# Gated delta-rule and softmax attention layers with per-layer embedding gates

A Trainium2 kernel in Tile, and a series of changes to it. Each change is traced through the code, then its result is given.

The kernel runs two layers over 512 tokens of width 1024, with activations kept transposed as eight [128, 512] tiles. For the large projections, weights and activations are split into high and low float32r parts, and TensorE sums three products per k tile; its outputs take PSUM tags `mm` and `aux`, four slots each. The first layer joins a chunked gated delta rule with position-biased attention, the second uses forget-gated attention, and each ends in a per-layer embedding gate. Most SBUF intermediates share tag `t2` with 66 slots, each slot returning when all accesses of its tile are done. The final loop works by 128-token rows and halves of 512 columns, with gate weights preloaded in `gw`, and the semaphores are derived from the tile accesses.

## The inputs

The reference program's inputs, by name, type and shape:

~~~text
x: float32 [1, 512, 1024]
p: float32 [2, 1, 512, 256]
norm_g: float32 [2, 1024]
w_in_ab: float32 [1, 1024, 4104]
conv_w: float32 [1, 4, 1536]
a_log: float32 [1, 4]
dt_bias: float32 [1, 4]
gdn_norm_g: float32 [1, 128]
w_out_ab: float32 [1, 1024, 1024]
w_in_c: float32 [1, 1024, 4104]
forget_b: float32 [1, 8]
w_out_c: float32 [1, 1024, 1024]
ple_norm_g: float32 [2, 1024]
w_ple_gate: float32 [2, 1024, 1024]
w_ple_proj: float32 [2, 256, 1024]
final_g: float32 [1024]
~~~

## The kernel

This version passes the check below.

~~~python
import math
from contextlib import ExitStack
import concourse.bass as bass
import concourse.tile as tile
from concourse import mybir
from concourse.masks import make_identity
from concourse._compat import with_exitstack
F32 = mybir.dt.float32
F32R = mybir.dt.float32r
BF16 = mybir.dt.bfloat16
AF = mybir.ActivationFunctionType
ALU = mybir.AluOpType
AX = mybir.AxisListType
P = 128
S = 512
D = 1024
KT = D // P
NT = S // P
HD = 128
GH = 4
MH = 4
FH = 8
EPS = 1e-6
NEG = -1e30
SCALE = HD ** -0.5
@with_exitstack
def kernel_body(
    ctx: ExitStack, tc: tile.TileContext,
    x, p, norm_g, w_in_ab, conv_w, a_log, dt_bias, gdn_norm_g, w_out_ab,
    w_in_c, forget_b, w_out_c, ple_norm_g, w_ple_gate, w_ple_proj, final_g, out,
):
    nc = tc.nc
    V, A, G, T = nc.vector, nc.scalar, nc.gpsimd, nc.tensor
    const = ctx.enter_context(tc.tile_pool(name="const", bufs=1))
    wp = ctx.enter_context(tc.tile_pool(name="wp", bufs=1))
    gp = ctx.enter_context(tc.tile_pool(name="gp", bufs=1))
    sm = ctx.enter_context(tc.tile_pool(name="sm", bufs=1))
    dram = ctx.enter_context(tc.tile_pool(name="dram", bufs=1, space=bass.MemoryType.DRAM))
    psA = ctx.enter_context(tc.tile_pool(name="psA", bufs=4, space=bass.MemoryType.PSUM))
    psB = ctx.enter_context(tc.tile_pool(name="psB", bufs=4, space=bass.MemoryType.PSUM))
    uid = [0]
    def nm(s):
        uid[0] += 1
        return f"{s}_{uid[0]}"
    def t2(s, dt=F32, shape=(P, S)):
        return gp.tile(list(shape), dt, name=nm(s), tag="t2", bufs=66)
    def t4(s, dt=F32, shape=(P, 1024)):
        return gp.tile(list(shape), dt, name=nm(s), tag="t4", bufs=4)
    def mmps(s, shape=(P, S)):
        return psA.tile(list(shape), F32, name=nm(s), tag="mm")
    def auxps(s, shape=(P, S)):
        return psB.tile(list(shape), F32, name=nm(s), tag="aux")
    def small(s, shape, dt=F32):
        n = nm(s)
        return sm.tile(list(shape), dt, name=n, tag=n)
    def smallr(s, shape, bufs=3):
        return sm.tile(list(shape), F32, name=nm(s), tag=s, bufs=bufs)
        if dbg and name in dbg:
            nc.sync.dma_start(dbg[name], ap)
    ident = const.tile([P, P], F32, name="ident")
    make_identity(nc, ident)
    identb = const.tile([P, P], BF16, name="identb")
    V.tensor_copy(identb, ident)
    ones = const.tile([P, P], F32, name="ones")
    G.memset(ones, 1.0)
    zero = const.tile([P, P], F32, name="zero")
    G.memset(zero, 0.0)
    cmask = const.tile([P, P], F32, name="cmask")
    G.affine_select(out=cmask, in_=zero, pattern=[[-1, P]], compare_op=ALU.is_ge, fill=NEG,
                    base=0, channel_multiplier=1)
    cmaskb = const.tile([P, P], BF16, name="cmaskb")
    V.tensor_copy(cmaskb, cmask)
    gmask = const.tile([P, P], F32, name="gmask")
    G.affine_select(out=gmask, in_=zero, pattern=[[1, P]], compare_op=ALU.is_ge, fill=NEG,
                    base=0, channel_multiplier=-1)
    G.memset(gmask[0:64, 64:128], NEG)
    offm = const.tile([P, P], F32, name="offm")
    G.memset(offm, 0.0)
    G.memset(offm[32:64, 0:32], 1.0)
    G.memset(offm[96:128, 64:96], 1.0)
    reset = const.tile([P, S], F32, name="reset")
    G.memset(reset, 1.0)
    G.memset(reset.rearrange("p (c i) -> p c i", i=64)[:, :, 0:1], 0.0)
    xr = {}
    for hf in range(2):
        for t in range(NT):
            xr[t, hf] = t2("xr")
            nc.sync.dma_start(xr[t, hf], x[0, t * P:(t + 1) * P, hf * 512:(hf + 1) * 512])
    NV = 81
    vrow = small("vrow", [NV, P])
    nc.sync.dma_start(vrow[0:16], norm_g.rearrange("i (f q) -> (i f) q", q=P))
    nc.sync.dma_start(vrow[16:32], ple_norm_g.rearrange("i (f q) -> (i f) q", q=P))
    nc.sync.dma_start(vrow[32:33], gdn_norm_g)
    nc.sync.dma_start(vrow[33:81], conv_w[0].rearrange("k (f q) -> (k f) q", q=P))
    gate_raw = {}
    for nme, w, c0 in (("ab", w_in_ab[0], 1536), ("f", w_in_c[0], 3072)):
        gate_raw[nme] = small("graw", [P, KT, 8])
        nc.sync.dma_start(gate_raw[nme], w[:, c0:c0 + 8].rearrange("(k q) c -> q k c", q=P))
    alog = small("alog", [32, 1])
    G.memset(alog, 0.0)
    nc.sync.dma_start(alog[0:4], a_log.rearrange("o h -> h o"))
    gbias = small("gbias", [P, 1])
    G.memset(gbias, 0.0)
    nc.sync.dma_start(gbias[0:4], dt_bias.rearrange("o h -> h o"))
    gsgn = small("gsgn", [P, 1])
    G.memset(gsgn, 1.0)
    G.memset(gsgn[64:128], -1.0)
    fbias = small("fbias", [32, 1])
    G.memset(fbias, 0.0)
    nc.sync.dma_start(fbias[0:8], forget_b.rearrange("o h -> h o"))
    vps = auxps("vps", (P, P))
    T.transpose(vps[:, 0:NV], vrow, ident[0:NV, 0:NV])
    vec = small("vec", [P, NV])
    V.tensor_copy(vec, vps[:, 0:NV])
    ng = lambda i, f: vec[:, i * 8 + f:i * 8 + f + 1]
    pg = lambda i, f: vec[:, 16 + i * 8 + f:16 + i * 8 + f + 1]
    gdng = vec[:, 32:33]
    cw = lambda k, f: vec[:, 33 + k * 12 + f:33 + k * 12 + f + 1]
    def split_act(src, scale, hi, lo):
        A.activation(hi, src, AF.Copy, scale=scale)
        V.scalar_tensor_tensor(out=lo, in0=src, scalar=scale, in1=hi.bitcast(F32),
                               op0=ALU.mult, op1=ALU.subtract)
    def wload(view, a, c):
        raw = wp.tile([P, a, c], F32, name=nm("raw"), tag="raw", bufs=2)
        nc.sync.dma_start(raw, view)
        return raw
    def wsplit(raw, a, c):
        hi = wp.tile([P, a, c], F32R, name=nm("whi"), tag="whi", bufs=3)
        lo = wp.tile([P, a, c], F32R, name=nm("wlo"), tag="wlo", bufs=3)
        A.activation(hi, raw, AF.Copy)
        G.tensor_tensor(out=lo, in0=raw, in1=hi.bitcast(F32), op=ALU.subtract)
        return hi, lo
    def wpair(w, c0):
        raw = wload(w[:, c0:c0 + 256].rearrange("(k q) c -> q k c", q=P), KT, 256)
        return [wsplit(raw[:, :, j * P:(j + 1) * P], KT, P) for j in range(2)]
    def unitT(w2, h):
        hi, lo = w2
        ps = mmps("u")
        for k in range(KT):
            hh, hl = h[k]
            T.matmul(ps, lhsT=hi[:, k, :], rhs=hh, start=(k == 0), stop=False)
            T.matmul(ps, lhsT=hi[:, k, :], rhs=hl, start=False, stop=False)
            T.matmul(ps, lhsT=lo[:, k, :], rhs=hh, start=False, stop=(k == KT - 1))
        return ps
    def rowsV(w, c0, h):
        pss = [mmps("vr") for _ in range(NT)]
        for kc in range(2):
            raw = wload(w[kc * 512:(kc + 1) * 512, c0:c0 + 512].rearrange("(k q) c -> q k c", q=P), 4, 512)
            for k2 in range(2):
                hi, lo = wsplit(raw[:, 2 * k2:2 * k2 + 2, :], 2, 512)
                for t in range(NT):
                    for j in range(2):
                        k = kc * 4 + k2 * 2 + j
                        hh, hl = (a[:, t * P:(t + 1) * P] for a in h[k])
                        T.matmul(pss[t], lhsT=hh, rhs=hi[:, j, :], start=(k == 0), stop=False)
                        T.matmul(pss[t], lhsT=hl, rhs=hi[:, j, :], start=False, stop=False)
                        T.matmul(pss[t], lhsT=hh, rhs=lo[:, j, :], start=False, stop=(k == KT - 1))
        return pss
    def newh(xs, gain):
        h = []
        for f in range(KT):
            hi, lo = t2("hhi", F32R), t2("hlo", F32R)
            split_act(xs[f], gain(f), hi, lo)
            h.append((hi, lo))
        return h
    def sumsq(xs):
        acc = None
        for f in range(KT):
            sq = t2("sq")
            A.activation(sq, xs[f], AF.Square)
            if acc is None:
                acc = sq
            else:
                G.tensor_add(sq, sq, acc)
                acc = sq
        return acc
    def rstd_of(dst, src, scale):
        V.tensor_scalar(out=dst, in0=src, scalar1=scale, scalar2=EPS, op0=ALU.mult, op1=ALU.add)
        A.activation(dst, dst, AF.Ln)
        A.activation(dst, dst, AF.Exp, scale=-0.5)
    def rstd_bc(xs):
        acc = sumsq(xs)
        ps = auxps("ssps")
        T.matmul(ps, lhsT=ones, rhs=acc, start=True, stop=True)
        r = t2("rstd")
        rstd_of(r, ps, 1.0 / D)
        return r
    def rstd_rows(r):
        ps = auxps("rrps", (P, NT, P))
        for t in range(NT):
            T.transpose(ps[:, t, :], r[:, t * P:(t + 1) * P], ident)
        rr = small("rrow", [P, NT])
        V.tensor_copy(rr, ps[:, :, 0])
        return rr
    def gate_unit(name, cols, h):
        st = t4("gst", F32R, (P, KT, P))
        V.tensor_copy(st, zero[:, None, :].to_broadcast([P, KT, P]))
        raw = gate_raw[name]
        for r0, c0, n in cols:
            A.activation(st[:, :, r0:r0 + n], raw[:, :, c0:c0 + n], AF.Copy)
            V.tensor_tensor(out=st[:, :, r0 + 32:r0 + 32 + n], in0=raw[:, :, c0:c0 + n],
                            in1=st[:, :, r0:r0 + n].bitcast(F32), op=ALU.subtract)
        ps = mmps("gate")
        for k in range(KT):
            T.matmul(ps, lhsT=st[:, k, :], rhs=h[k][0], start=(k == 0), stop=False)
            T.matmul(ps, lhsT=st[:, k, :], rhs=h[k][1], start=False, stop=(k == KT - 1))
        return ps
    def softplus(y, R):
        ab = t2("spa")
        A.activation(ab[R], y[R], AF.Abs)
        A.activation(ab[R], ab[R], AF.Exp, scale=-1.0)
        V.tensor_scalar(out=ab[R], in0=ab[R], scalar1=1.0, scalar2=None, op0=ALU.add)
        A.activation(ab[R], ab[R], AF.Ln)
        V.scalar_tensor_tensor(out=y[R], in0=y[R], scalar=0.0, in1=ab[R], op0=ALU.max, op1=ALU.add)
    def attention(qT, kT, vh, bias):
        mx, nmx, sums = smallr("mx", [P, NT]), smallr("nmx", [P, NT]), smallr("sums", [P, NT])
        pr = []
        for i in range(NT):
            n = (i + 1) * P
            ps = auxps("S")
            T.matmul(ps[:, 0:n], lhsT=qT[:, i * P:(i + 1) * P], rhs=kT[:, 0:n], start=True, stop=False)
            T.matmul(ps[:, i * P:n], lhsT=identb, rhs=cmaskb, start=False, stop=True)
            pt = t2("P")
            V.tensor_tensor_reduce(out=pt[:, 0:n], in0=ps[:, 0:n], in1=bias[:, 0:n], scale=1.0, scalar=0.0,
                                   op0=ALU.add, op1=ALU.max, accum_out=mx[:, i:i + 1])
            V.tensor_scalar(out=nmx[:, i:i + 1], in0=mx[:, i:i + 1], scalar1=-1.0, scalar2=None, op0=ALU.mult)
            A.activation(pt[:, 0:n], pt[:, 0:n], AF.Exp, bias=nmx[:, i:i + 1], accum_out=sums[:, i:i + 1])
            pr.append(pt)
        rs = smallr("rs", [P, NT])
        V.reciprocal(rs, sums)
        for i in range(NT):
            n = (i + 1) * P
            V.tensor_scalar(out=pr[i][:, 0:n], in0=pr[i][:, 0:n], scalar1=rs[:, i:i + 1], scalar2=None,
                            op0=ALU.mult)
        pts = []
        for j in range(NT):
            ps = auxps("PTp")
            for i in range(j, NT):
                T.transpose(ps[:, i * P:(i + 1) * P], pr[i][:, j * P:(j + 1) * P], ident)
            pt = t2("PT")
            A.activation(pt[:, j * P:S], ps[:, j * P:S], AF.Copy)
            pts.append(pt)
        ps = auxps("O")
        for j in range(NT):
            T.matmul(ps[:, j * P:S], lhsT=vh(j), rhs=pts[j][:, j * P:S], start=(j == 0), stop=(j == NT - 1))
        return ps
    def gated(oT, zps, rstd):
        zt = t2("z")
        V.tensor_tensor(out=zt, in0=zps, in1=rstd, op=ALU.mult)
        A.activation(zt, zt, AF.Silu)
        V.tensor_tensor(out=zt, in0=zt, in1=oT, op=ALU.mult)
        hi, lo = t2("yhi", F32R), t2("ylo", F32R)
        A.activation(hi, zt, AF.Copy)
        V.tensor_tensor(out=lo, in0=zt, in1=hi.bitcast(F32), op=ALU.subtract)
        return hi, lo
    def load_pT(i):
        rows = []
        for t in range(NT):
            r = smallr("prow", [P, 256], bufs=4)
            nc.sync.dma_start(r, p[i, 0, t * P:(t + 1) * P, :])
            rows.append(r)
        res = []
        for k in range(2):
            ps = auxps("pT")
            for t in range(NT):
                T.transpose(ps[:, t * P:(t + 1) * P], rows[t][:, k * P:(k + 1) * P], ident)
            hi, lo = t2("phi", F32R), t2("plo", F32R)
            A.activation(hi, ps, AF.Copy)
            V.tensor_tensor(out=lo, in0=ps, in1=hi.bitcast(F32), op=ALU.subtract)
            res.append((hi, lo))
        return res
    def ple_weights(i):
        res = []
        for c in range(2):
            raw = wp.tile([P, 2, 512], F32, name=nm("pw"), tag="raw", bufs=2)
            nc.sync.dma_start(raw, w_ple_proj[i, :, c * 512:(c + 1) * 512].rearrange("(k q) c -> q k c", q=P))
            hi, lo = [], []
            for k in range(2):
                a, b = t2("pwhi", F32R), t2("pwlo", F32R)
                A.activation(a, raw[:, k], AF.Copy)
                G.tensor_tensor(out=b, in0=raw[:, k], in1=a.bitcast(F32), op=ALU.subtract)
                hi.append(a)
                lo.append(b)
            res.append((hi, lo))
        return res
    xT = []
    h = []
    for f in range(KT):
        ps = auxps("xT")
        for t in range(NT):
            T.transpose(ps[:, t * P:(t + 1) * P], xr[t, f // 4][:, (f % 4) * P:(f % 4 + 1) * P], ident)
        xt = t2("x0")
        V.tensor_copy(xt, ps)
        xT.append(xt)
        hi, lo = t2("hhi", F32R), t2("hlo", F32R)
        split_act(xt, ng(0, f), hi, lo)
        h.append((hi, lo))
    rstd = rstd_bc(xT)
    gps = gate_unit("ab", [(0, 0, 4), (64, 4, 4)], h)
    gb = t2("gb")
    G.memset(gb, 0.0)
    tl = t2("tl")
    y = t2("gy")
    for r0 in (0, 64):
        A.activation(tl[r0:r0 + 32], gps[r0 + 32:r0 + 64], AF.Copy)
        V.tensor_tensor(out=y[r0:r0 + 32], in0=gps[r0:r0 + 32], in1=tl[r0:r0 + 32], op=ALU.add)
        V.tensor_tensor(out=y[r0:r0 + 32], in0=y[r0:r0 + 32], in1=rstd[r0:r0 + 32], op=ALU.mult)
        R = slice(r0, r0 + 32)
        V.tensor_scalar(out=y[R], in0=y[R], scalar1=gsgn[R], scalar2=gbias[R], op0=ALU.mult, op1=ALU.add)
        softplus(y, R)
    nea = small("nea", [32, 1])
    A.activation(nea, alog, AF.Exp)
    V.tensor_scalar(out=nea, in0=nea, scalar1=-1.0, scalar2=None, op0=ALU.mult)
    V.tensor_scalar(out=y[0:32], in0=y[0:32], scalar1=nea, scalar2=None, op0=ALU.mult)
    V.tensor_tensor_scan(out=gb[0:32], data0=reset[0:32], data1=y[0:32], initial=0.0, op0=ALU.mult, op1=ALU.add)
    A.activation(gb[64:96], y[64:96], AF.Exp, scale=-1.0)
    ps = auxps("gbT", (P, NT, P))
    for t in range(NT):
        T.transpose(ps[:, t, :], gb[:, t * P:(t + 1) * P], ident)
    Gp, bp = small("Gp", [P, GH, NT]), small("bp", [P, GH, NT])
    V.tensor_copy(Gp, ps[:, :, 0:4].rearrange("p t h -> p h t"))
    V.tensor_copy(bp, ps[:, :, 64:68].rearrange("p t h -> p h t"))
    gd = dram.tile([GH, S], F32, name="gd")
    nc.gpsimd.dma_start(gd, gb[0:4])
    Gb = []
    for hh in range(GH):
        b = t2("Gb")
        nc.gpsimd.dma_start(b, gd[hh:hh + 1, :].to_broadcast([P, S]))
        Gb.append(b)
    GL = small("GL", [P, GH, NT])
    decay, EG = [], []
    for hh in range(GH):
        for c in range(2):
            V.tensor_copy(GL[c * 64:(c + 1) * 64, hh, :],
                          Gb[hh].rearrange("p (t i) -> p t i", i=P)[c * 64:(c + 1) * 64, :, c * 64 + 63])
        d = t2("decay")
        for t in range(NT):
            V.scalar_tensor_tensor(out=d[:, t * P:(t + 1) * P], in0=Gb[hh][:, t * P:(t + 1) * P],
                                   scalar=Gp[:, hh, t:t + 1], in1=gmask, op0=ALU.subtract, op1=ALU.add)
        A.activation(d, d, AF.Exp)
        decay.append(d)
        A.activation(Gb[hh], Gb[hh], AF.Exp)
        EG.append(Gb[hh])
    eGL = small("eGL", [P, GH, 8])
    for hh in range(GH):
        V.tensor_copy(eGL[:, hh, :], EG[hh].rearrange("p (c i) -> p c i", i=64)[:, :, 63])
    eGp, eGLG = small("eGp", [P, GH, NT]), small("eGLG", [P, GH, NT])
    A.activation(eGp, Gp, AF.Exp)
    V.tensor_tensor(out=GL, in0=GL, in1=Gp, op=ALU.subtract)
    A.activation(eGLG, GL, AF.Exp)
    qkv = [None] * 12
    for f0 in (4, 0, 8, 6, 2, 10):
        ws = wpair(w_in_ab[0], f0 * P)
        for j in range(2):
            f = f0 + j
            ps = unitT(ws[j], h)
            u = t2("cu")
            V.tensor_tensor(out=u, in0=ps, in1=rstd, op=ALU.mult)
            acc = t2("cacc")
            V.tensor_scalar(out=acc, in0=u, scalar1=cw(3, f), scalar2=None, op0=ALU.mult)
            for tap in range(3):
                o = 3 - tap
                V.scalar_tensor_tensor(out=acc[:, o:], in0=u[:, 0:S - o], scalar=cw(tap, f), in1=acc[:, o:],
                                       op0=ALU.mult, op1=ALU.add)
            A.activation(acc, acc, AF.Silu)
            qkv[f] = acc
    qT, kT, vT = qkv[0:4], qkv[4:8], qkv[8:12]
    ssq, ssk = small("ssq", [P, GH, NT]), small("ssk", [P, GH, NT])
    krow, vrow_ = [], []
    for hh in range(GH):
        for src, dst, keep in ((qT, ssq, None), (kT, ssk, krow), (vT, None, vrow_)):
            ps = auxps("tr", (P, NT, P))
            for t in range(NT):
                T.transpose(ps[:, t, :], src[hh][:, t * P:(t + 1) * P], ident)
            if dst is not None:
                sq = t2("sqr", shape=(P, NT, P))
                A.activation(sq, ps, AF.Square)
                V.tensor_reduce(out=dst[:, hh, :], in_=sq, axis=AX.X, op=ALU.add)
            if keep is not None:
                r = t2("row", shape=(P, NT, P))
                V.tensor_copy(r, ps)
                keep.append(r)
    bR2, nbR2, Rinv = small("bR2", [P, GH, NT]), small("nbR2", [P, GH, NT]), small("Rinv", [P, GH, NT])
    V.tensor_scalar(out=ssk, in0=ssk, scalar1=EPS, scalar2=None, op0=ALU.add)
    V.reciprocal(bR2, ssk)
    V.tensor_tensor(out=bR2, in0=bR2, in1=bp, op=ALU.mult)
    V.tensor_scalar(out=nbR2, in0=bR2, scalar1=-1.0, scalar2=None, op0=ALU.mult)
    A.activation(Rinv, ssk, AF.Ln)
    A.activation(Rinv, Rinv, AF.Exp, scale=0.5)
    oeps = small("oeps", [P, GH, NT])
    V.tensor_scalar(out=oeps, in0=ssq, scalar1=EPS, scalar2=EPS * HD, op0=ALU.add, op1=ALU.mult)
    b3 = lambda a, hh: a[:, hh, :].unsqueeze(2).to_broadcast([P, NT, P])
    qk, kn = [], []
    kd = dram.tile([4, GH, NT, 32, 32], F32, name="kd")
    for hh in range(GH):
        a, b = t2("qk"), t2("kn")
        for t in range(NT):
            c = slice(t * P, (t + 1) * P)
            ps = auxps("kk", (P, 2, P))
            T.matmul(ps[:, 0, :], lhsT=kT[hh][:, c], rhs=kT[hh][:, c], start=True, stop=True)
            T.matmul(ps[:, 1, :], lhsT=kT[hh][:, c], rhs=qT[hh][:, c], start=True, stop=True)
            V.scalar_tensor_tensor(out=b[:, c], in0=ps[:, 0, :], scalar=bR2[:, hh, t:t + 1], in1=decay[hh][:, c],
                                   op0=ALU.mult, op1=ALU.mult)
            V.tensor_tensor(out=a[:, c], in0=ps[:, 1, :], in1=decay[hh][:, c], op=ALU.mult)
        qk.append(a)
        kn.append(b)
        for bl in range(4):
            nc.gpsimd.dma_start(kd[bl, hh].rearrange("t r c -> r t c"),
                                b.rearrange("p (t i) -> p t i", i=P)[bl * 32:(bl + 1) * 32, :, bl * 32:(bl + 1) * 32])
    NB = 64
    ub = t4("ub", shape=(NB, 32, 32))
    nc.gpsimd.dma_start(ub, kd.rearrange("b h t r c -> (b h t) r c"))
    vb = t4("vb", shape=(NB, 32, 32))
    V.tensor_copy(vb, zero[0:NB, 0:32].unsqueeze(1).to_broadcast([NB, 32, 32]))
    V.tensor_copy(vb.rearrange("p a b -> p (a b)")[:, 0:1024:33], ones[0:NB, 0:32])
    tmp = t4("tmpb", shape=(NB, 32, 32))
    for j in range(31, 0, -1):
        n = 32 - j
        tv = tmp.rearrange("p a b -> p (a b)")[:, 0:j * n].rearrange("p (a b) -> p a b", b=n)
        V.tensor_tensor(out=tv, in0=ub[:, 0:j, j:j + 1].to_broadcast([NB, j, n]),
                        in1=vb[:, j:j + 1, j:32].to_broadcast([NB, j, n]), op=ALU.mult)
        V.tensor_tensor(out=vb[:, 0:j, j:32], in0=vb[:, 0:j, j:32], in1=tv, op=ALU.subtract)
    vbT = t4("vbT", shape=(NB, 32, 32))
    V.tensor_copy(vbT, vb.rearrange("p a b -> p b a"))
    xd = dram.tile([2, 4, GH, NT, 32, 32], F32, name="xd")
    nc.gpsimd.dma_start(xd[0].rearrange("b h t r c -> (b h t) r c"), vb)
    nc.gpsimd.dma_start(xd[1].rearrange("b h t r c -> (b h t) r c"), vbT)
    zT = []
    for hh in range(GH):
        bdT, bd = t2("bdT", shape=(P, NT, P)), t2("bd", shape=(P, NT, P))
        for k, dst in ((0, bdT), (1, bd)):
            G.memset(dst, 0.0)
            for bl in range(4):
                nc.gpsimd.dma_start(dst[bl * 32:(bl + 1) * 32, :, bl * 32:(bl + 1) * 32],
                                    xd[k, bl, hh].rearrange("t r c -> r t c"))
        ps = auxps("t1", (P, NT, P))
        for t in range(NT):
            T.matmul(ps[:, t, :], lhsT=kn[hh][:, t * P:(t + 1) * P], rhs=bd[:, t, :], start=True, stop=True)
        t1 = t2("t1", shape=(P, NT, P))
        V.tensor_tensor(out=t1, in0=ps, in1=offm.unsqueeze(1).to_broadcast([P, NT, P]), op=ALU.mult)
        ps = auxps("t2", (P, NT, P))
        for t in range(NT):
            T.matmul(ps[:, t, :], lhsT=t1[:, t, :], rhs=bdT[:, t, :], start=True, stop=True)
        V.tensor_tensor(out=bdT, in0=bdT, in1=ps, op=ALU.subtract)
        zT.append(bdT)
    us, wqs, kds = [], [], []
    for hh in range(GH):
        vr, kr = vrow_[hh], krow[hh]
        V.tensor_tensor(out=vr, in0=vr, in1=b3(Rinv, hh), op=ALU.mult)
        ek, kdc = t2("ek", shape=(P, NT, P)), t2("kdc", shape=(P, NT, P))
        V.tensor_tensor(out=ek, in0=kr, in1=b3(eGp, hh), op=ALU.mult)
        V.tensor_tensor(out=kdc, in0=kr, in1=b3(eGLG, hh), op=ALU.mult)
        ps = auxps("u", (P, NT, P))
        for t in range(NT):
            T.matmul(ps[:, t, :], lhsT=zT[hh][:, t, :], rhs=vr[:, t, :], start=True, stop=True)
        u = t2("u", shape=(P, NT, P))
        V.tensor_tensor(out=u, in0=ps, in1=b3(bR2, hh), op=ALU.mult)
        ps = auxps("w", (P, NT, P))
        for t in range(NT):
            T.matmul(ps[:, t, :], lhsT=ek[:, t, :], rhs=zT[hh][:, t, :], start=True, stop=True)
        wq = t4("wq", shape=(P, NT, 4, 64))
        V.tensor_tensor(out=wq[:, :, 1:3, :], in0=qT[hh].rearrange("p (t c i) -> p t c i", c=2, i=64),
                        in1=EG[hh].rearrange("p (t c i) -> p t c i", c=2, i=64), op=ALU.mult)
        A.activation(wq[:, :, 0, :], ps[:, :, 0:64], AF.Copy)
        A.activation(wq[:, :, 3, :], ps[:, :, 64:128], AF.Copy)
        us.append(u)
        wqs.append(wq)
        kds.append(kdc)
    oTa = [t2("oTa") for _ in range(GH)]
    st = None
    for t in range(NT):
        vn = t2("vn", shape=(P, GH, P))
        o1 = t2("o1", shape=(P, GH, P))
        for c in range(2):
            n = 2 * t + c
            R = slice(c * 64, (c + 1) * 64)
            Ro = slice((1 - c) * 64, (2 - c) * 64)
            if st is not None:
                ps = auxps("ws", (P, GH, P))
                for hh in range(GH):
                    T.matmul(ps[:, hh, :], lhsT=wqs[hh][:, t, 2 * c:2 * c + 2, :], rhs=st[:, hh, :],
                             start=True, stop=True)
                A.activation(o1[R], ps[Ro], AF.Copy)
                for hh in range(GH):
                    V.scalar_tensor_tensor(out=vn[R, hh, :], in0=ps[R, hh, :], scalar=nbR2[R, hh, t:t + 1],
                                           in1=us[hh][R, t, :], op0=ALU.mult, op1=ALU.add)
            else:
                for hh in range(GH):
                    V.tensor_copy(vn[R, hh, :], us[hh][R, t, :])
                G.memset(o1[R], 0.0)
            if n < 7:
                ps = auxps("su", (P, GH, P))
                for hh in range(GH):
                    T.matmul(ps[:, hh, :], lhsT=kds[hh][R, t, :], rhs=vn[R, hh, :], start=True, stop=True)
                st2 = t2("st", shape=(P, GH, P))
                if st is None:
                    A.activation(st2, ps, AF.Copy)
                else:
                    for hh in range(GH):
                        V.scalar_tensor_tensor(out=st2[:, hh, :], in0=st[:, hh, :], scalar=eGL[:, hh, n:n + 1],
                                               in1=ps[:, hh, :], op0=ALU.mult, op1=ALU.add)
                st = st2
        ps = auxps("oi", (P, GH, P))
        for hh in range(GH):
            T.matmul(ps[:, hh, :], lhsT=qk[hh][:, t * P:(t + 1) * P], rhs=vn[:, hh, :], start=True, stop=True)
        V.tensor_tensor(out=o1, in0=ps, in1=o1, op=ALU.add)
        sq = t2("osq", shape=(P, GH, P))
        A.activation(sq, o1, AF.Square)
        r = smallr("ors", [P, GH])
        V.tensor_reduce(out=r, in_=sq, axis=AX.X, op=ALU.add)
        V.scalar_tensor_tensor(out=r, in0=r, scalar=1.0 / HD, in1=oeps[:, :, t], op0=ALU.mult, op1=ALU.add)
        A.activation(r, r, AF.Ln)
        A.activation(r, r, AF.Exp, scale=-0.5)
        V.tensor_tensor(out=o1, in0=o1, in1=r.unsqueeze(2).to_broadcast([P, GH, P]), op=ALU.mult)
        ps = auxps("oT", (P, GH, P))
        for hh in range(GH):
            T.transpose(ps[:, hh, :], o1[:, hh, :], ident)
            V.tensor_scalar(out=oTa[hh][:, t * P:(t + 1) * P], in0=ps[:, hh, :], scalar1=gdng, scalar2=None,
                            op0=ALU.mult)
    rstds = t2("rstds")
    V.tensor_scalar(out=rstds, in0=rstd, scalar1=SCALE, scalar2=None, op0=ALU.mult)
    rrow = rstd_rows(rstd)
    B0 = 1544
    vrows = []
    for t, ps in enumerate(rowsV(w_in_ab[0], B0 + 1024, h)):
        vt = t2("vb")
        A.activation(vt, ps, AF.Copy, scale=rrow[:, t:t + 1])
        vrows.append(vt)
    iot = small("iot", [P, S])
    G.iota(iot, pattern=[[1, S]], base=0, channel_multiplier=0, allow_small_or_imprecise_dtypes=True)
    oTb = []
    for h0 in (0, 2):
        wq_ = wpair(w_in_ab[0], B0 + h0 * P)
        wk_ = wpair(w_in_ab[0], B0 + 512 + h0 * P)
        for j in range(2):
            hh = h0 + j
            q, k = t2("qb"), t2("kb")
            V.tensor_tensor(out=q, in0=unitT(wq_[j], h), in1=rstds, op=ALU.mult)
            V.tensor_tensor(out=k, in0=unitT(wk_[j], h), in1=rstd, op=ALU.mult)
            bias = t2("bias")
            G.tensor_scalar(out=bias, in0=iot, scalar1=2.0 ** (-8.0 * (hh + 1) / MH), scalar2=None, op0=ALU.mult)
            ps = attention(q, k, lambda i: vrows[i][:, hh * P:(hh + 1) * P], bias)
            o = t2("oTb")
            A.activation(o, ps, AF.Copy)
            oTb.append(o)
    def mix_out(w_in, z0, w_out, oT, h, rstd, xT):
        y = []
        for f0 in range(0, KT, 2):
            ws = wpair(w_in, z0 + f0 * P)
            for j in range(2):
                y.append(gated(oT[f0 + j], unitT(ws[j], h), rstd))
        res = []
        for f0 in range(0, KT, 2):
            ws = wpair(w_out, f0 * P)
            for j in range(2):
                ps = unitT(ws[j], y)
                xn = t2("x1")
                V.tensor_tensor(out=xn, in0=ps, in1=xT[f0 + j], op=ALU.add)
                res.append(xn)
        return res
    pT = load_pT(0)
    pw = ple_weights(0)
    x1 = mix_out(w_in_ab[0], 3080, w_out_ab[0], oTa + oTb, h, rstd, xT)
    h = newh(x1, lambda f: pg(0, f))
    rstd = rstd_bc(x1)
    xT = []
    for f0 in range(0, KT, 2):
        ws = wpair(w_ple_gate[0], f0 * P)
        for j in range(2):
            f = f0 + j
            pp = auxps("pp")
            whi, wlo = pw[f // 4]
            c = slice((f % 4) * P, (f % 4 + 1) * P)
            for k in range(2):
                T.matmul(pp, lhsT=whi[k][:, c], rhs=pT[k][0], start=(k == 0), stop=False)
                T.matmul(pp, lhsT=whi[k][:, c], rhs=pT[k][1], start=False, stop=False)
                T.matmul(pp, lhsT=wlo[k][:, c], rhs=pT[k][0], start=False, stop=(k == 1))
            ps = unitT(ws[j], h)
            gt = t2("gt")
            V.tensor_tensor(out=gt, in0=ps, in1=rstd, op=ALU.mult)
            A.activation(gt, gt, AF.Sigmoid)
            V.tensor_tensor(out=gt, in0=gt, in1=pp, op=ALU.mult)
            G.tensor_add(x1[f], x1[f], gt)
            xT.append(x1[f])
    h = newh(xT, lambda f: ng(1, f))
    rstd = rstd_bc(xT)
    fps = gate_unit("f", [(0, 0, 8)], h)
    R = slice(0, 32)
    tl, y, cs = t2("ftl"), t2("fy"), t2("fcs")
    A.activation(tl[R], fps[32:64], AF.Copy)
    V.tensor_tensor(out=y[R], in0=fps[R], in1=tl[R], op=ALU.add)
    V.tensor_tensor(out=y[R], in0=y[R], in1=rstd[R], op=ALU.mult)
    V.tensor_scalar(out=y[R], in0=y[R], scalar1=fbias, scalar2=-1.0, op0=ALU.add, op1=ALU.mult)
    softplus(y, R)
    G.memset(tl[R], 1.0)
    V.tensor_tensor_scan(out=cs[R], data0=tl[R], data1=y[R], initial=0.0, op0=ALU.mult, op1=ALU.add)
    cd = dram.tile([FH, S], F32, name="cd")
    nc.gpsimd.dma_start(cd, cs[0:8])
    rstds = t2("rstds")
    V.tensor_scalar(out=rstds, in0=rstd, scalar1=SCALE, scalar2=None, op0=ALU.mult)
    rrow = rstd_rows(rstd)
    vrows = []
    for half in range(2):
        vs = []
        for t, ps in enumerate(rowsV(w_in_c[0], 2048 + half * 512, h)):
            vt = t2("vc")
            A.activation(vt, ps, AF.Copy, scale=rrow[:, t:t + 1])
            vs.append(vt)
        vrows.append(vs)
    oTc = []
    for h0 in range(0, FH, 2):
        wq_ = wpair(w_in_c[0], h0 * P)
        wk_ = wpair(w_in_c[0], 1024 + h0 * P)
        for j in range(2):
            hh = h0 + j
            q, k = t2("qc"), t2("kc")
            V.tensor_tensor(out=q, in0=unitT(wq_[j], h), in1=rstds, op=ALU.mult)
            V.tensor_tensor(out=k, in0=unitT(wk_[j], h), in1=rstd, op=ALU.mult)
            bias = t2("biasc")
            nc.gpsimd.dma_start(bias, cd[hh:hh + 1, :].to_broadcast([P, S]))
            ps = attention(q, k, lambda i: vrows[hh // 4][i][:, (hh % 4) * P:(hh % 4 + 1) * P], bias)
            o = t2("oTc")
            A.activation(o, ps, AF.Copy)
            oTc.append(o)
    pT = load_pT(1)
    pw = ple_weights(1)
    fg = small("fg", [P, D])
    nc.sync.dma_start(fg, final_g.unsqueeze(0).to_broadcast([P, D]))
    x3 = mix_out(w_in_c[0], 3080, w_out_c[0], oTc, h, rstd, xT)
    h = newh(x3, lambda f: pg(1, f))
    rstd = rstd_bc(x3)
    rrow = rstd_rows(rstd)
    ppr = []
    for t in range(NT):
        tt = slice(t * P, (t + 1) * P)
        pr = t4("ppr")
        for c in range(2):
            pp = auxps("pp")
            whi, wlo = pw[c]
            for k in range(2):
                T.matmul(pp, lhsT=pT[k][0][:, tt], rhs=whi[k], start=(k == 0), stop=False)
                T.matmul(pp, lhsT=pT[k][1][:, tt], rhs=whi[k], start=False, stop=False)
                T.matmul(pp, lhsT=pT[k][0][:, tt], rhs=wlo[k], start=False, stop=(k == 1))
            V.tensor_copy(pr[:, c * 512:(c + 1) * 512], pp)
        ppr.append(pr)
    gw = {}
    for c in range(2):
        for kc in range(2):
            raw = wload(w_ple_gate[1, kc * 512:(kc + 1) * 512, c * 512:(c + 1) * 512]
                        .rearrange("(k q) c -> q k c", q=P), 4, 512)
            for k in range(4):
                hi, lo = t2("gwhi", F32R), t2("gwlo", F32R)
                A.activation(hi, raw[:, k], AF.Copy)
                G.tensor_tensor(out=lo, in0=raw[:, k], in1=hi.bitcast(F32), op=ALU.subtract)
                gw[kc * 4 + k, c] = (hi, lo)
    for t in range(NT):
        tt = slice(t * P, (t + 1) * P)
        xo = []
        ss = smallr("fss", [P, 2])
        for c in range(2):
            xps = auxps("x3r")
            for f in range(4):
                T.transpose(xps[:, f * P:(f + 1) * P], x3[c * 4 + f][:, tt], ident)
            ps = mmps("fg")
            for k in range(KT):
                hh, hl = h[k]
                hi, lo = gw[k, c]
                T.matmul(ps, lhsT=hh[:, tt], rhs=hi, start=(k == 0), stop=False)
                T.matmul(ps, lhsT=hl[:, tt], rhs=hi, start=False, stop=False)
                T.matmul(ps, lhsT=hh[:, tt], rhs=lo, start=False, stop=(k == KT - 1))
            gt = t2("fgt")
            A.activation(gt, ps, AF.Sigmoid, scale=rrow[:, t:t + 1])
            V.tensor_tensor(out=gt, in0=gt, in1=ppr[t][:, c * 512:(c + 1) * 512], op=ALU.mult)
            V.tensor_tensor(out=gt, in0=gt, in1=xps, op=ALU.add)
            sq = t2("fsq")
            A.activation(sq, gt, AF.Square, accum_out=ss[:, c:c + 1])
            xo.append(gt)
        r = smallr("fr", [P, 1])
        V.tensor_tensor(out=r, in0=ss[:, 0:1], in1=ss[:, 1:2], op=ALU.add)
        rstd_of(r, r, 1.0 / D)
        for c in range(2):
            V.scalar_tensor_tensor(out=xo[c], in0=xo[c], scalar=r, in1=fg[:, c * 512:(c + 1) * 512],
                                   op0=ALU.mult, op1=ALU.mult)
            nc.sync.dma_start(out[0, tt, c * 512:(c + 1) * 512], xo[c])
_INS = ["x", "p", "norm_g", "w_in_ab", "conv_w", "a_log", "dt_bias", "gdn_norm_g", "w_out_ab",
        "w_in_c", "forget_b", "w_out_c", "ple_norm_g", "w_ple_gate", "w_ple_proj", "final_g"]
_OUTS = [((1, 512, 1024), "float32")]
def kernel(**inputs):
    import numpy as _np
    import concourse.bacc as _bacc
    import concourse.tile as _tile
    from concourse import mybir as _mybir
    from concourse.bass_utils import run_bass_kernel_spmd as _run
    nc = _bacc.Bacc("TRN2", target_bir_lowering=False, num_devices=1)
    arrays, args = {}, []
    for name in _INS:
        a = _np.ascontiguousarray(inputs[name])
        arrays[f"in_{name}_dram"] = a
        args.append(nc.dram_tensor(f"in_{name}_dram", a.shape, _mybir.dt.from_np(a.dtype), kind="ExternalInput").ap())
    for i, (shape, dtype) in enumerate(_OUTS):
        dt = _mybir.dt.from_np(_np.dtype(dtype))
        args.append(nc.dram_tensor(f"out_{i}_dram", shape, dt, kind="ExternalOutput").ap())
    with _tile.TileContext(nc) as tc:
        kernel_body(tc, *args)
    r = _run(nc, [arrays], core_ids=[0])
    return r.results[0]["out_0_dram"]
~~~

## The check

Each version is built for the chip and then run in the instruction-level simulator with its race detector on. The run must end, and the outputs must be finite and agree with the reference within bounds. A version can fail by a data race (a PSUM bank conflict among them), a semaphore race, a deadlock, NaN or inf, wrong values, a read of memory that it has not written, or a refusal by the build. The simulator fills memory that was never written with NaN and refuses most reads of bytes that still belong to an earlier tile. Tile gives a tile its slot at its first write; tiles of one tag take their slots in the order in which the code first writes them, while other ready work may be reordered; a deadlock over slots is found when the kernel is built.

## Change 1, to the kernel above

This one passes the check and is taken as given; a later change starts from it.

~~~diff
--- before.py
+++ after.py
@@ -27,7 +27,7 @@
 def kernel_body(
     ctx: ExitStack, tc: tile.TileContext,
     x, p, norm_g, w_in_ab, conv_w, a_log, dt_bias, gdn_norm_g, w_out_ab,
-    w_in_c, forget_b, w_out_c, ple_norm_g, w_ple_gate, w_ple_proj, final_g, out,
+    w_in_c, forget_b, w_out_c, ple_norm_g, w_ple_gate, w_ple_proj, final_g, out, dbg=None,
 ):
     nc = tc.nc
     V, A, G, T = nc.vector, nc.scalar, nc.gpsimd, nc.tensor
@@ -55,6 +55,7 @@
         return sm.tile(list(shape), dt, name=n, tag=n)
     def smallr(s, shape, bufs=3):
         return sm.tile(list(shape), F32, name=nm(s), tag=s, bufs=bufs)
+    def dump(name, ap):
         if dbg and name in dbg:
             nc.sync.dma_start(dbg[name], ap)
     ident = const.tile([P, P], F32, name="ident")
@@ -314,6 +315,7 @@
     V.tensor_scalar(out=y[0:32], in0=y[0:32], scalar1=nea, scalar2=None, op0=ALU.mult)
     V.tensor_tensor_scan(out=gb[0:32], data0=reset[0:32], data1=y[0:32], initial=0.0, op0=ALU.mult, op1=ALU.add)
     A.activation(gb[64:96], y[64:96], AF.Exp, scale=-1.0)
+    dump("gb", gb)
     ps = auxps("gbT", (P, NT, P))
     for t in range(NT):
         T.transpose(ps[:, t, :], gb[:, t * P:(t + 1) * P], ident)
@@ -443,6 +445,7 @@
             T.matmul(ps[:, t, :], lhsT=t1[:, t, :], rhs=bdT[:, t, :], start=True, stop=True)
         V.tensor_tensor(out=bdT, in0=bdT, in1=ps, op=ALU.subtract)
         zT.append(bdT)
+    dump("zT0", zT[0].rearrange("p a b -> p (a b)"))
     us, wqs, kds = [], [], []
     for hh in range(GH):
         vr, kr = vrow_[hh], krow[hh]
@@ -466,6 +469,7 @@
         us.append(u)
         wqs.append(wq)
         kds.append(kdc)
+    dump("u0", us[0].rearrange("p a b -> p (a b)"))
     oTa = [t2("oTa") for _ in range(GH)]
     st = None
     for t in range(NT):
@@ -517,6 +521,7 @@
             T.transpose(ps[:, hh, :], o1[:, hh, :], ident)
             V.tensor_scalar(out=oTa[hh][:, t * P:(t + 1) * P], in0=ps[:, hh, :], scalar1=gdng, scalar2=None,
                             op0=ALU.mult)
+    dump("oT0", oTa[0])
     rstds = t2("rstds")
     V.tensor_scalar(out=rstds, in0=rstd, scalar1=SCALE, scalar2=None, op0=ALU.mult)
     rrow = rstd_rows(rstd)
@@ -543,6 +548,7 @@
             o = t2("oTb")
             A.activation(o, ps, AF.Copy)
             oTb.append(o)
+    dump("oT4", oTb[0])
     def mix_out(w_in, z0, w_out, oT, h, rstd, xT):
         y = []
         for f0 in range(0, KT, 2):
@@ -561,6 +567,7 @@
     pT = load_pT(0)
     pw = ple_weights(0)
     x1 = mix_out(w_in_ab[0], 3080, w_out_ab[0], oTa + oTb, h, rstd, xT)
+    dump("x1", x1[0])
     h = newh(x1, lambda f: pg(0, f))
     rstd = rstd_bc(x1)
     xT = []
@@ -582,6 +589,7 @@
             V.tensor_tensor(out=gt, in0=gt, in1=pp, op=ALU.mult)
             G.tensor_add(x1[f], x1[f], gt)
             xT.append(x1[f])
+    dump("x2", xT[0])
     h = newh(xT, lambda f: ng(1, f))
     rstd = rstd_bc(xT)
     fps = gate_unit("f", [(0, 0, 8)], h)
@@ -627,6 +635,7 @@
     fg = small("fg", [P, D])
     nc.sync.dma_start(fg, final_g.unsqueeze(0).to_broadcast([P, D]))
     x3 = mix_out(w_in_c[0], 3080, w_out_c[0], oTc, h, rstd, xT)
+    dump("x3", x3[0])
     h = newh(x3, lambda f: pg(1, f))
     rstd = rstd_bc(x3)
     rrow = rstd_rows(rstd)
~~~

## Change 2, to the kernel above

~~~diff
--- before.py
+++ after.py
@@ -27,7 +27,7 @@
 def kernel_body(
     ctx: ExitStack, tc: tile.TileContext,
     x, p, norm_g, w_in_ab, conv_w, a_log, dt_bias, gdn_norm_g, w_out_ab,
-    w_in_c, forget_b, w_out_c, ple_norm_g, w_ple_gate, w_ple_proj, final_g, out,
+    w_in_c, forget_b, w_out_c, ple_norm_g, w_ple_gate, w_ple_proj, final_g, out, dbg=None,
 ):
     nc = tc.nc
     V, A, G, T = nc.vector, nc.scalar, nc.gpsimd, nc.tensor
@@ -43,7 +43,9 @@
         uid[0] += 1
         return f"{s}_{uid[0]}"
     def t2(s, dt=F32, shape=(P, S)):
-        return gp.tile(list(shape), dt, name=nm(s), tag="t2", bufs=66)
+        return gp.tile(list(shape), dt, name=nm(s), tag="t2", bufs=54)
+    def tg(s, tag, bufs, dt=F32, shape=(P, S)):
+        return gp.tile(list(shape), dt, name=nm(s), tag=tag, bufs=bufs)
     def t4(s, dt=F32, shape=(P, 1024)):
         return gp.tile(list(shape), dt, name=nm(s), tag="t4", bufs=4)
     def mmps(s, shape=(P, S)):
~~~

The change lowers `bufs` of tag `t2` from 66 to 54 and adds an unused helper `tg` and an unused argument `dbg`. Two things are to be checked: whether the `t2` tiles live together in `mix_out`, among them `xT`, `h`, `rstd`, `pT`, `pw`, `oT` and `y`, fit in 54 slots, and whether `x3`, `h` and all of `gw` fit in 54 slots before the final loop.

In `mix_out`, `xT` holds 8 tiles, `h` 16, `rstd` 1, `pT` 4, `pw` 8 and `oT` 8, which is 45. Each `gated` call takes `zt`, `hi` and `lo` and makes the last read of one `oT` tile. Before the eighth call 37 + 14 + 1 = 52 are held; `zt` makes 53, `oT[7]` leaves, and `hi` and `lo` make 54 even with `h` still counted. This place fits.

Before the final loop, `x3` holds 8 and `h` 16, while `pT` and `pw` had their last reads in the `ppr` loop. The `gw` loops write 16 pairs. After fifteen pairs 24 + 30 = 54 slots are taken, and `hi` of `gw[7, 1]` has none.

Every `gt` comes later under the same tag, so it gets no slot either. Without `gt`, no `ps` or `xps` is read out, and the passes at `t` = 0 and 1 hold all four `mm` and all four `aux` slots. `x3`, `h` and the written `gw` tiles still have reads at `t` = 2 and 3, which need those slots, so no `t2` slot returns.

Verdict: it deadlocks.

Result: the version deadlocked.

~~~text
DeadlockException: Deadlock detected!
Tile gwhi_1142_5460 (needed by I-5462, InstActivation from kernel.py::655) is waiting for a slot of tag 't2' of pool 'gp' (bufs=54); all of that tag's slots are held by gwhi_1109_5394, gwhi_1111_5398, gwhi_1113_5402, gwhi_1115_5406, gwhi_1118_5412, gwhi_1120_5416, gwhi_1122_5420, gwhi_1124_5424, gwhi_1127_5430, gwhi_1129_5434, gwhi_1131_5438, gwhi_1133_5442, gwhi_1136_5448, gwhi_1138_5452, gwhi_1140_5456, gwlo_1110_5395, gwlo_1112_5399, gwlo_1114_5403, gwlo_1116_5407, gwlo_1119_5413, gwlo_1121_5417, gwlo_1123_5421, gwlo_1125_5425, gwlo_1128_5431, gwlo_1130_5435, gwlo_1132_5439, gwlo_1134_5443, [cut]
[cut]
~~~

## Change 3, on top of change 1

This one passes the check and is taken as given; later changes start from it.

~~~diff
--- before.py
+++ after.py
@@ -367,6 +367,7 @@
             A.activation(acc, acc, AF.Silu)
             qkv[f] = acc
     qT, kT, vT = qkv[0:4], qkv[4:8], qkv[8:12]
+    dump("q0", qT[0]); dump("k0", kT[0]); dump("v0", vT[0])
     ssq, ssk = small("ssq", [P, GH, NT]), small("ssk", [P, GH, NT])
     krow, vrow_ = [], []
     for hh in range(GH):
~~~

## Change 4, on top of change 3

~~~diff
--- before.py
+++ after.py
@@ -668,6 +668,12 @@
         xo = []
         ss = smallr("fss", [P, 2])
         for c in range(2):
+            pp = auxps("pp")
+            whi, wlo = pw[c]
+            for k in range(2):
+                T.matmul(pp, lhsT=pT[k][0][:, tt], rhs=whi[k], start=(k == 0), stop=False)
+                T.matmul(pp, lhsT=pT[k][1][:, tt], rhs=whi[k], start=False, stop=False)
+                T.matmul(pp, lhsT=pT[k][0][:, tt], rhs=wlo[k], start=False, stop=(k == 1))
             xps = auxps("x3r")
             for f in range(4):
                 T.transpose(xps[:, f * P:(f + 1) * P], x3[c * 4 + f][:, tt], ident)
~~~

The change recomputes the product of `pT` and `pw` into a new `pp` tile at each `t` and `c` of the final loop, where nothing reads it. Two things are to be checked: whether the 66 slots of `t2` hold `pT` and `pw` together with `x3`, `h` and all of `gw`, and whether each unread `pp` gives its `aux` slot back to later tiles.

The added matmuls read `pT` and `pw` in every pass of the final loop, so their 4 + 8 = 12 tiles of `t2` stay held beyond the `ppr` loop. `x3` holds 8 and `h` 16, which makes 36. The `gw` loops, which stand before the final loop, write 16 pairs. After fifteen pairs 36 + 30 = 66 slots are taken, and `hi` of `gw[7, 1]` finds none.

The only accesses of a new `pp` are its six matmuls, whose operands are all present, so it gives its `aux` slot back when they finish. `xps` differs: it is released only after `V.tensor_tensor(out=gt, in0=gt, in1=xps, op=ALU.add)`. Its `gt` is a `t2` tile first written after `gw[7, 1]`, so it has no slot.

The passes at `t` = 0 and 1 therefore leave four `xps` in the four `aux` slots and four unread `ps` in the four `mm` slots. At `t` = 2 `pp` cannot get an `aux` slot. The remaining reads of `pT`, `pw`, `x3`, `h` and the written `gw` tiles lie in those blocked passes, so none of the 66 slots is released and the wait is circular.

Verdict: it deadlocks.

Result: the version deadlocked.

~~~text
DeadlockException: Deadlock detected!
Tile gwhi_1142_5460 (needed by I-5462, InstActivation from kernel.py::663) is waiting for a slot of tag 't2' of pool 'gp' (bufs=66); all of that tag's slots are held by gwhi_1109_5394, gwhi_1111_5398, gwhi_1113_5402, gwhi_1115_5406, gwhi_1118_5412, gwhi_1120_5416, gwhi_1122_5420, gwhi_1124_5424, gwhi_1127_5430, gwhi_1129_5434, gwhi_1131_5438, gwhi_1133_5442, gwhi_1136_5448, gwhi_1138_5452, gwhi_1140_5456, gwlo_1110_5395, gwlo_1112_5399, gwlo_1114_5403, gwlo_1116_5407, gwlo_1119_5413, gwlo_1121_5417, gwlo_1123_5421, gwlo_1125_5425, gwlo_1128_5431, gwlo_1130_5435, gwlo_1132_5439, gwlo_1134_5443, [cut]
[cut]
~~~

## Change 5, on top of change 3

~~~diff
--- before.py
+++ after.py
@@ -680,7 +680,7 @@
                 T.matmul(ps, lhsT=hh[:, tt], rhs=lo, start=False, stop=(k == KT - 1))
             gt = t2("fgt")
             A.activation(gt, ps, AF.Sigmoid, scale=rrow[:, t:t + 1])
-            V.tensor_tensor(out=gt, in0=gt, in1=ppr[t][:, c * 512:(c + 1) * 512], op=ALU.mult)
+            V.tensor_tensor(out=gt, in0=gt, in1=pp, op=ALU.mult)
             V.tensor_tensor(out=gt, in0=gt, in1=xps, op=ALU.add)
             sq = t2("fsq")
             A.activation(sq, gt, AF.Square, accum_out=ss[:, c:c + 1])
~~~

The change makes the final loop multiply `gt` by `pp` in place of the matching slice of `ppr[t]`. Two things are to be checked: whether `pp` at that line holds the product for the current `t` and `c`, and whether the `aux` slot of `pp` remains its own until its last read while the `xps` tiles take slots of the same tag.

In the version it starts from, `pp = auxps("pp")` runs in the gate loop of the first layer and in the `ppr` loop; the final loop never assigns `pp`. The name therefore stays bound to the last tile of the `ppr` loop, made at `t` = 3 and `c` = 1. Its six matmuls took `tt` = 384:512 and `pw[1]`, so it holds rows 384 to 511 and columns 512 to 1023 of the product. The final loop makes eight passes, and all eight multiply by this one tile. At `t` = 0, `c` = 0 the needed product is rows 0 to 127 and columns 0 to 511. Only the pass at `t` = 3, `c` = 1 gets its own factor.

The `aux` slot of `pp` is released after its last access, now at `t` = 3, `c` = 1. The `xps` tiles rotate through the other three slots, each freed by its add into `gt`, so the bytes stay intact and nothing blocks.

The shapes agree, so the loop completes with a wrong `gt` in seven passes. `ss` is summed from `gt`, so even rows 384 to 511 get a wrong `r`, and the output is wrong.

Verdict: it gives wrong values.

Result: the version gave wrong values.

~~~text
output 0 (1, 512, 1024): relative error 4.086e-02 (under 2e-2 is asked for); farthest at (0, 52, 401): -3.7300970554351807 for -2.7379722595214844
~~~
